# A change to a kernel

A Trainium2 kernel in Tile for eight cores. Each change is traced through the code before it is run; then its result is given, and at the end why.

## The inputs

From the reference program:

~~~python
D_MODEL = 2048
BATCH = 1
SEQ = 512
DEPTH = 1
MEM_LEN = 256
DA_HEADS = 4
DA_HEAD_DIM = 128
DA_V_DIM = 2 * DA_HEAD_DIM
RET_HEADS = 4
RET_QK_DIM = 128
RET_V_DIM = 256
MIX_WIDTH = DA_HEADS * DA_V_DIM + RET_HEADS * RET_V_DIM
COL_SIZES = (
    DA_HEADS * 2 * DA_HEAD_DIM,
    DA_HEADS * 2 * DA_HEAD_DIM,
    DA_HEADS * DA_V_DIM,
    RET_HEADS * RET_QK_DIM,
    RET_HEADS * RET_QK_DIM,
    RET_HEADS * RET_V_DIM,
    RET_HEADS * RET_V_DIM,
)
IN_COLS = sum(COL_SIZES)
XATTN_HEADS = 4
XATTN_HEAD_DIM = D_MODEL // XATTN_HEADS
D_FF = ((8 * D_MODEL + 3 * 256 - 1) // (3 * 256)) * 256
BLOCK = 128
CHUNK = 128
NORM_EPS = 1e-6
NEG_INF = -1e30
kernel_name = "hybrid_diffattn_retention_block"
_drawn_inputs = setup_float32
def setup_float32(seed: int = 0) -> dict:
    key = jax.random.key(0)
    ks = jax.random.split(key, 24)
    f32 = jnp.float32
    def w(k, shape, fan_in):
        return jax.random.normal(k, shape, f32) * fan_in ** -0.5
    def gain(k, shape):
        return 1.0 + 0.02 * jax.random.normal(k, shape, f32)
    return {
        "x": jax.random.normal(ks[0], (BATCH, SEQ, D_MODEL), f32),
        "mem": jax.random.normal(ks[1], (BATCH, MEM_LEN, D_MODEL), f32),
        "norm_mix_g": gain(ks[2], (DEPTH, D_MODEL)),
        "w_in": w(ks[3], (DEPTH, D_MODEL, IN_COLS), D_MODEL),
        "lambda_q1": 0.1 * jax.random.normal(ks[4], (DEPTH, DA_HEAD_DIM), f32),
        "lambda_k1": 0.1 * jax.random.normal(ks[5], (DEPTH, DA_HEAD_DIM), f32),
        "lambda_q2": 0.1 * jax.random.normal(ks[6], (DEPTH, DA_HEAD_DIM), f32),
        "lambda_k2": 0.1 * jax.random.normal(ks[7], (DEPTH, DA_HEAD_DIM), f32),
        "da_subln_g": gain(ks[8], (DEPTH, DA_V_DIM)),
        "w_o": w(ks[9], (DEPTH, MIX_WIDTH, D_MODEL), MIX_WIDTH),
        "norm_x_g": gain(ks[10], (DEPTH, D_MODEL)),
        "norm_mem_g": gain(ks[11], (DEPTH, D_MODEL)),
        "w_xq": w(ks[12], (DEPTH, D_MODEL, D_MODEL), D_MODEL),
        "w_xk": w(ks[13], (DEPTH, D_MODEL, D_MODEL), D_MODEL),
        "w_xv": w(ks[14], (DEPTH, D_MODEL, D_MODEL), D_MODEL),
        "w_xo": w(ks[15], (DEPTH, D_MODEL, D_MODEL), D_MODEL),
        "norm_ffn_g": gain(ks[16], (DEPTH, D_MODEL)),
        "w_gate": w(ks[17], (DEPTH, D_MODEL, D_FF), D_MODEL),
        "w_up": w(ks[18], (DEPTH, D_MODEL, D_FF), D_MODEL),
        "w_down": w(ks[19], (DEPTH, D_FF, D_MODEL), D_FF),
        "norm_f_g": gain(ks[20], (D_MODEL,)),
    }
def setup_float32(seed=0):
    import zlib
    import numpy as np
    out = dict(_drawn_inputs(seed))
    spreads = {}
    factors = {'lambda_q1': 6.996,
     'da_subln_g': 5.815,
     'norm_x_g': 8.0,
     'norm_mem_g': 8.0,
     'norm_ffn_g': 4.615,
     'norm_f_g': 2.872}
    for name, (base, spread) in spreads.items():
        noise = np.random.default_rng([zlib.crc32(name.encode()), seed]).standard_normal(out[name].shape)
        drawn = base * np.exp(spread * noise) if base else spread * noise
        out[name] = __import__('jax').numpy.asarray(drawn.astype(out[name].dtype))
    for name, factor in factors.items():
        out[name] = (out[name] * factor).astype(out[name].dtype)
    return out
def setup_inputs():
    return {k: jnp.asarray(v).astype(jnp.bfloat16) for k, v in setup_float32(0).items()}
~~~

## The kernel

This version passes the check below. Parts that the changes do not touch are left out, as marked.

~~~python
import math
import numpy as np
from concourse import mybir
import concourse.bass as bass
BF = mybir.dt.bfloat16
HF = mybir.dt.float16
F32 = mybir.dt.float32
I32 = mybir.dt.int32
ACT = mybir.ActivationFunctionType
ALU = mybir.AluOpType
AX = mybir.AxisListType
G8 = [list(range(8))]
C8 = ("core_a", "core_b", "hbm")
EPS = 1e-6
LAM_INIT = 0.8 - 0.6 * math.exp(-0.3 * 0)
def input_shard_spec():
    return {
        "w_o": (None, None, C8),
        "norm_x_g": (None, C8),
        "w_xq": (None, None, ("core_a", "core_b")),
        "w_xk": (None, None, ("core_a", "core_b")),
        "w_xv": (None, None, C8),
# ... lines 23 to 35 left out
    tab = np.zeros((8, 128, 1160), np.float32)
# ... lines 37 to 51 left out
def kernel(tc, ins, outs):
    nc = tc.nc
    V, S, P, T, Q = nc.vector, nc.scalar, nc.gpsimd, nc.tensor, nc.sync
# ... lines 55 to 57 left out
    pid = Q.partition_id()
    pid_a = S.partition_id()
    pid_t = T.partition_id()
    pid_v = V.partition_id()
    jt = (pid_t % 2) * 128
    jv = (pid_v % 2) * 128
    pairv = (pid_v // 2) * 2
    ET = mybir.EngineType
    with tc.sbuf_pool(name="sb", bufs=1) as sp, tc.sbuf_pool(name="wk", bufs=2) as wp, \
# ... lines 67 to 69 left out
        def big():
            return pp.tile([128, 512], F32, name="pb", tag="b")
        def fbank():
            return pf.tile([128, 512], F32, name="pfb", tag="f")
        def small(shape, dt):
            return pq.tile(shape, dt, name="pss", tag="s")
        def collective(srcs, dsts, pats, stream=None):
            with tc.collective(replica_groups=G8, shared_outs=[d for d in dsts], sems=1, stream=stream) as cc:
                (r,) = cc.sems
                tot = 0
                for s, d, pat in zip(srcs, dsts, pats):
                    tot += cc.remote_dma_broadcast_einops(d, s, remote_sem=r, repeat=pat)
                cc.wait_inc(r, tot, acquire=[d for d in dsts])
        xT = sp.tile([128, 16, 512], BF, name="xT", tag="C")
        xg = sp.tile([128, 16, 512], HF, name="xg", tag="U")
        W = sp.tile([128, 16, 768], BF, name="W", tag="A")
        xoT = sp.tile([128, 2, 512], BF, name="xoT")
        gm = sp.tile([128, 2, 16], BF, name="gm")
        wv = ins["w_in"][0].rearrange("(k p) c -> p k c", p=128)
        def load_w(eng, p, a, b):
            r, h = p // 4, p % 4
            for o, d, w in ((h * 256 + r * 5120, 0, 256), (1024 + h * 256 + r * (2560 - h * 128), 256, 128),
                            (1152 + h * 256 + r * (1920 - h * 128), 384, 128), (2048 + h * 256 + r * 2048, 512, 256)):
                eng.dma_start(out=W[:, a:b, d:d + w], in_=wv[:, a:b, bass.ds(o, w)])
        def load_x(a, b):
            Q.dma_start_transpose(out=xT[:, a:b, :], in_=x2d[:, a * 128:b * 128])
        lamr = sp.tile([1, 4, 128], BF, name="lamr")
        gsub = sp.tile([128, 2], BF, name="gsub")
        gxb = sp.tile([128, 4], BF, name="gxb")
        tab = sp.tile([128, 1024], F32, name="tab", tag="T2")
        biasT, decT = tab[:, 0:512], tab[:, 512:1024]
        idc = sp.tile([128, 136], F32, name="idc")
        idf, cst = idc[:, 0:128], idc[:, 128:136]
        load_x(0, 1)
        load_w(S, pid_a, 0, 1)
        Q.dma_start_transpose(out=gm[:, 0:1, :], in_=ins["norm_mix_g"][0].rearrange("(k p) -> k p", p=128))
        load_x(1, 2)
        load_w(S, pid_a, 1, 2)
        load_x(2, 4)
        load_w(Q, pid, 2, 4)
        load_x(4, 8)
        load_w(Q, pid, 4, 8)
        load_x(8, 16)
        load_w(Q, pid, 8, 12)
        load_w(Q, pid, 12, 16)
        for i, nm in enumerate(("lambda_q1", "lambda_k1", "lambda_q2", "lambda_k2")):
            P.dma_start(out=lamr[:, i, :], in_=ins[nm][0:1, :])
        P.dma_start(out=gsub[:], in_=ins["da_subln_g"][0].rearrange("(t p) -> p t", p=128))
        P.dma_start(out=gxb[:, 0:2], in_=ins["norm_x_g"][0].rearrange("(t p) -> p t", p=128))
        P.dma_start(out=gxb[:, 2:4], in_=ins["norm_ffn_g"][0].rearrange("(t p) -> p t", p=128))
        tabv = tab_d[bass.ds(pid * 128, 128), :]
        Q.dma_start(out=tab[:], in_=tabv[:, 0:1024])
        Q.dma_start(out=idc[:], in_=tabv[:, 1024:1160])
        memT = sp.tile([128, 16, 256], BF, name="memT", tag="G0")
        Q.dma_start_transpose(out=memT[:], in_=mem2d[:, :])
        Q.dma_start_transpose(out=gm[:, 1:2, :], in_=ins["norm_mem_g"][0].rearrange("(k p) -> k p", p=128))
        wvx = sp.tile([128, 16, 256], BF, name="wvx", tag="G1")
        Q.dma_start(out=wvx[:], in_=ins["w_xv"][0].rearrange("(k p) c -> p k c", p=128))
        wk = sp.tile([128, 16, 512], BF, name="wk", tag="D")
        wkv = ins["w_xk"][0].rearrange("(k p) c -> p k c", p=128)
        for a in (0, 8):
            Q.dma_start(out=wk[:, a:a + 8], in_=wkv[:, a:a + 8])
        WqT = sp.tile([128, 4, 2048], BF, name="WqT", tag="B")
        Q.dma_start_transpose(out=WqT[:], in_=ins["w_xq"][0])
        Q.dma_start_transpose(out=xoT[:], in_=x2d[:, bass.ds(pid * 256, 256)])
        wC = sp.tile([128, 2, 16, 256], BF, name="wC", tag="C")
        wo, wxo = wC[:, 0], wC[:, 1]
        paced = []
        def bulk(out, in_, depth=3):
            d = Q.dma_start(out=out, in_=in_)
            if len(paced) >= depth:
                tc.add_manual_dep(d.ins, paced[-depth].ins.name, mybir.DependencyInfo(
                    mybir.DependencyClass.Sync, mybir.DependencyReason.DATA), reason="prefetch depth")
            paced.append(d)
        for dst, nm in ((wo, "w_o"), (wxo, "w_xo")):
            src = ins[nm][0].rearrange("(k p) c -> p k c", p=128)
            for a in (0, 8):
                bulk(dst[:, a:a + 8], src[:, a:a + 8])
        ones = sp.tile([128, 128], F32, name="ones")
        V.memset(ones[:], 1.0)
        mean1 = sp.tile([128, 1], BF, name="mean1")
        V.memset(mean1[:], 1.0 / 2048.0)
        gmf = sp.tile([128, 2, 16], F32, name="gmf")
        V.tensor_copy(gmf[:, 0, :], gm[:, 0, :])
        def rsqrt(out, ms, w):
            m = wp.tile([128, 4], F32, name="nm", tag="nm")
            t = wp.tile([128, 4], F32, name="nt", tag="nt")
            m, t = m[:, 0:w], t[:, 0:w]
            V.tensor_scalar(m, ms, -0.5, -0.5 * EPS, ALU.mult, ALU.add)
            yield
            V.tensor_scalar(out.bitcast(I32), m.bitcast(I32), -0.5, 519526879.0, ALU.mult, ALU.add)
            yield
            for _ in range(2):
                if w == 1:
                    V.tensor_scalar(t, out, out, m, ALU.mult, ALU.mult)
                else:
                    V.tensor_tensor(t, out, out, ALU.mult)
                    yield
                    V.tensor_tensor(t, t, m, ALU.mult)
                yield
                V.scalar_tensor_tensor(out, t, 1.5, out, ALU.add, ALU.mult)
                yield
        def run(*gens):
            gens = list(gens)
            while gens:
                for g in list(gens):
                    try:
                        next(g)
                    except StopIteration:
                        gens.remove(g)
        def bcast(out, r, n, bank):
            dg = wp.tile([128, 4, 128], F32, name="dg", tag="bt", bufs=3)
            V.tensor_tensor(dg[:, 0:n], idf.unsqueeze(1).to_broadcast([128, n, 128]),
                            r.unsqueeze(2).to_broadcast([128, n, 128]), ALU.mult)
            for t in range(n):
                T.matmul(bank[:, t * 128:(t + 1) * 128], ones[:], dg[:, t], start=True, stop=True)
            S.copy(out, bank)
        pj = [big() for _ in range(4)] + [fbank() for _ in range(2)]
        acc = sp.tile([128, 2, 512], F32, name="acc", tag="T0")
        def square_group(src, width, a, n, col, first):
            sq = wp.tile([128, n, width], BF, name="sq", tag="rows", bufs=2)
# ... lines 191 to 207 left out
        def token_rms(ps, width, name):
            n = width // 128
            ms = sp.tile([128, n], F32, name="ms" + name)
            V.tensor_scalar(ms[:], ps[:], 1.0 / 2048.0, None, ALU.mult)
            r = sp.tile([128, n], F32, name="r" + name)
            run(rsqrt(r[:], ms[:], n))
            return r
        def scale_x(k):
            V.tensor_scalar(xg[:, k, :], xT[:, k, :], gmf[:, 0, k:k + 1], None, ALU.mult)
        def proj(k):
            for s in range(4):
                T.matmul(pj[s][:], W[:, k, s * 128:(s + 1) * 128], xg[:, k, :], start=(k == 0), stop=(k == 15))
            for t in range(4):
                T.matmul(pj[4 + t // 2][:, (t % 2) * 256:(t % 2) * 256 + 256], xg[:, k, t * 128:(t + 1) * 128],
                         W[:, k, 512:768], start=(k == 0 and t % 2 == 0), stop=(k == 15), skip_group_check=True)
        scale_x(0)
        proj(0)
        scale_x(1)
        proj(1)
        for k in (2, 3):
            scale_x(k)
        for k in (2, 3):
            proj(k)
        for k in range(4, 8):
            scale_x(k)
# ... lines 233 to 241 left out
        square_group(xT, 512, 12, 4, 0, False)
        proj(12)
        rx = token_rms(token_mean(512, 0), 512, "x")
        idh = sp.tile([128, 128], HF, name="idh")
        V.tensor_copy(idh[:], idf)
        gxf = sp.tile([128, 4], F32, name="gxf")
        V.tensor_copy(gxf[:], gxb[:])
        gda = sp.tile([128, 2], F32, name="gda")
        V.tensor_scalar(gda[:], gsub[:], cst[:, 3:4], None, ALU.mult)
        ltmp = sp.tile([1, 2, 128], F32, name="ltmp")
        ldot = sp.tile([1, 4], F32, name="ldot")
        for i in range(2):
            V.tensor_tensor_reduce(out=ltmp[:, i, :], in0=lamr[:, 2 * i, :], in1=lamr[:, 2 * i + 1, :],
                                   scale=1.0, scalar=0.0, op0=ALU.mult, op1=ALU.add, accum_out=ldot[:, i:i + 1])
        S.activation(ldot[:, 2:4], ldot[:, 0:2], ACT.Exp)
        lam1 = sp.tile([1, 1], F32, name="lam1")
        V.scalar_tensor_tensor(lam1[:], ldot[:, 2:3], LAM_INIT, ldot[:, 3:4], ALU.add, ALU.subtract)
        proj(13)
        lps = small([128, 1], F32)
        T.matmul(lps[:], ones[0:1, :], lam1[:], start=True, stop=True)
        coef = sp.tile([128, 2], F32, name="coef")
        V.tensor_copy(coef[:, 0:1], cst[:, 0:1])
        V.tensor_scalar(coef[:, 1:2], lps[:], cst[:, 4:5], None, ALU.mult)
        for k in range(14, 16):
            proj(k)
        rbx = sp.tile([128, 512], F32, name="rbx", tag="T5")
        bcast(rbx[:], rx, 4, small([128, 512], F32)[:])
        mg = memT[:].bitcast(HF)
        P.tensor_copy(gmf[:, 1, :], gm[:, 1, :])
        msq = [wp.tile([128, 8, 256], BF, name="msq%d" % g, tag="rows", bufs=2) for g in range(2)]
        for g in range(2):
            P.tensor_tensor(msq[g][:], memT[:, g * 8:g * 8 + 8, :], memT[:, g * 8:g * 8 + 8, :], ALU.mult)
            for k in range(g * 8, g * 8 + 8):
                P.tensor_scalar(mg[:, k, :], memT[:, k, :], gmf[:, 1, k:k + 1], None, ALU.mult)
        qk = sp.tile([128, 3, 512], HF, name="qk", tag="QK")
        q0, k0t, k1t = qk[:, 0], qk[:, 1], qk[:, 2]
        cv = sp.tile([128, 4, 512], HF, name="cv", tag="T3")
        c01 = cv[:, 0:2, :]
        vv = cv[:, 2:4, :].rearrange("p a (b f) -> p (a b) f", b=2)
        Fg = sp.tile([128, 2, 512], F32, name="Fg", tag="T1")
        def evacuate(hf):
            h = slice(hf * 256, hf * 256 + 256)
            V.scalar_tensor_tensor(k1t[:, h], pj[3][:, h], 128 ** -0.5, rbx[:, h], ALU.mult, ALU.mult)
            kr = wp.tile([128, 256], HF, name="kr", tag="on")
            S.activation(kr[:], k1t[:, h], ACT.Copy, scale=cst[:, 1:2])
            yield
            V.tensor_tensor(c01[:, 0, h], pj[0][:, h], rbx[:, h], ALU.mult)
            yield
            V.tensor_tensor(k0t[:, h], pj[2][:, h], rbx[:, h], ALU.mult)
            yield
            V.scalar_tensor_tensor(q0[:, h], c01[:, 0, h], cst[:, 2:3], kr[:], ALU.mult, ALU.add)
            yield
            V.tensor_tensor(c01[:, 1, h], pj[1][:, h], rbx[:, h], ALU.mult)
            yield
        def values(hf):
            for t in range(2 * hf, 2 * hf + 2):
                S.activation(vv[:, t, :], pj[4 + t // 2][:, (t % 2) * 256:(t % 2) * 256 + 256], ACT.Copy,
                             scale=rx[:, t:t + 1])
                yield
        ths = [None, None]
        def gate_tanh(hf):
            th = ths[hf] = wp.tile([128, 2, 256], HF, name="th", tag="th", bufs=1)
            S.activation(th[:], c01[:, :, hf * 256:hf * 256 + 256], ACT.Tanh, scale=0.5)
        def gate_mul(hf):
            h = slice(hf * 256, hf * 256 + 256)
            V.scalar_tensor_tensor(ths[hf][:], ths[hf][:], 1.0, c01[:, :, h], ALU.add, ALU.mult)
            for c in range(2):
                S.activation(Fg[:, c, h], ths[hf][:, c, :], ACT.Identity, scale=cst[:, 5:6], bias=gda[:, c:c + 1])
        xvT = sp.tile([128, 2, 256], BF, name="xvT")
        xvall = sp.tile([128, 8, 2, 256], BF, name="xvall", tag="G1")
        xkT = sp.tile([128, 4, 128], HF, name="xkT")
        M = sp.tile([128, 16, 128], HF, name="M", tag="M")
        N = sp.tile([128, 8, 256], BF, name="N", tag="N")
        rbm = sp.tile([128, 256], F32, name="rbm")
        def fill_rm():
            ps = small([128, 2], F32)
            for g in range(2):
                for k in range(8):
                    for t in range(2):
                        T.matmul(ps[:, t:t + 1], msq[g][:, k, t * 128:(t + 1) * 128], mean1[:],
                                 start=(g == 0 and k == 0 and t == 0), stop=(g == 1 and k == 7), skip_group_check=True)
                yield
            rm = sp.tile([128, 2], F32, name="rm")
            msm = sp.tile([128, 2], F32, name="msm")
            V.tensor_copy(msm[:], ps[:])
            run(rsqrt(rm[:], msm[:], 2))
            bcast(rbm[:], rm, 2, small([128, 256], F32)[:])
            yield
        def fill_xv():
            banks = [fbank(), fbank()]
            for c in range(2):
                for k in range(16):
                    T.matmul(banks[c][:, 0:256], wvx[:, k, c * 128:(c + 1) * 128], mg[:, k, :], start=(k == 0), stop=(k == 15))
                    if k % 4 == 3:
                        yield
            yield from fill_rm()
            for c in range(2):
                V.tensor_tensor(xvT[:, c, :], banks[c][:, 0:256], rbm[:], ALU.mult)
        def fill_xk():
            for c in range(4):
                ps = fbank()
                for k in range(16):
                    T.matmul(ps[:, 0:128], wk[:, k, c * 128:(c + 1) * 128], mg[:, k, bass.ds(jt, 128)],
                             start=(k == 0), stop=(k == 15))
                    if k % 8 == 7:
                        yield
                V.tensor_tensor(xkT[:, c, :], ps[:, 0:128], rbm[:, bass.ds(jv, 128)], ALU.mult)
        def fill_m():
            for g in range(4):
                ps = fbank()
                for d in range(4):
                    for c in range(4):
                        T.matmul(ps[:, d * 128:(d + 1) * 128], WqT[:, c, (g * 4 + d) * 128:(g * 4 + d + 1) * 128],
                                 xkT[:, c, :], start=(c == 0), stop=(c == 3))
                    if d % 2:
                        yield
                S.copy(M[:, g * 4:g * 4 + 4, :], ps[:].rearrange("p (d k) -> p d k", d=4))
        def fill_n():
            for h in range(4):
                for j in range(2):
                    ps = fbank()
                    for c in range(4):
                        T.matmul(ps[:, 0:256], xvall[:, 2 * h + c // 2, c % 2, j * 128:(j + 1) * 128],
                                 wxo[:, 4 * h + c, :], start=(c == 0), stop=(c == 3))
                    V.tensor_copy(N[:, 2 * h + j, :], ps[:, 0:256])
                    yield
        def chain(*gens):
            for g in gens:
                yield from g
        done = set()
        def mark(name):
            done.add(name)
            return
            yield
        fillers = chain(fill_xv(), mark("xv"), fill_xk(), fill_m(), mark("m"), fill_n(), mark("n"))
        def fill_to(name):
            while name not in done:
                next(fillers, None)
        def fill(n):
            for _ in range(n):
                next(fillers, None)
        mixed = [sp.tile([128, 2, 256], HF, name="mixed%d" % i) for i in range(2)]
        mixall = [sp.tile([128, 8, 2, 256], HF, name="mixall%d" % i, tag="G%d" % (2 + i)) for i in range(2)]
        hs = [dict() for _ in range(4)]
        def score(i):
            n = (i + 1) * 128
            qs = slice(i * 128, (i + 1) * 128)
            d = hs[i]
            if i < 2:
                b = small([128, 2, 256], F32)
                d["s"] = [b[:, 0, 0:n], b[:, 1, 0:n]]
            else:
                d["s"] = [big()[:, 0:n], big()[:, 0:n]]
            T.matmul(d["s"][0], q0[:, qs], k0t[:, 0:n], start=True, stop=True)
            T.matmul(d["s"][1], c01[:, 1, qs], k1t[:, 0:n], start=True, stop=True)
        def soft(i):
            n = (i + 1) * 128
            u0 = 384 - i * 128
            d = hs[i]
            st = d["st"] = wp.tile([128, 8], F32, name="st", tag="st")
            d["e"] = []
            for c in range(2):
                bt = wp.tile([128, 512], F32, name="bt", tag="bt", bufs=3)
                V.tensor_tensor_reduce(out=bt[:, 0:n], in0=d["s"][c], in1=biasT[:, u0:u0 + n], scale=-1.0,
                                       scalar=3.0e38, op0=ALU.add, op1=ALU.min, accum_out=st[:, c:c + 1])
                e = wp.tile([128, 512], HF, name="e%d" % c, tag="e%d" % c)
                S.activation(e[:, 0:n], bt[:, 0:n], ACT.Exp, bias=st[:, c:c + 1], scale=-1.0,
                             accum_out=st[:, 4 + c:5 + c])
                d["e"].append(e)
                yield
            td = d["td"] = wp.tile([128, 512], HF, name="td", tag="A")
            V.tensor_tensor(td[:, 0:n], d["s"][0], decT[:, u0:u0 + n], ALU.mult)
            yield
        def combine(i):
            d = hs[i]
            st = d["st"]
            V.reciprocal(st[:, 6:8], st[:, 4:6])
            yield
            V.tensor_tensor(st[:, 6:8], st[:, 6:8], coef[:], ALU.mult)
            yield
            dg = d["dg"] = wp.tile([128, 2, 128], HF, name="dgh", tag="dgh")
            for c in range(2):
                V.tensor_scalar(dg[:, c], idh[:], st[:, 6 + c:7 + c], None, ALU.mult)
                yield
        def flip(i):
            d = hs[i]
            pt = small([128, 4, 128], F32)
            for b in range(i + 1):
                bs = slice(b * 128, (b + 1) * 128)
                T.matmul(pt[:, b, :], d["td"][:, bs], idh[:], start=True, stop=False)
                for c in range(2):
                    T.matmul(pt[:, b, :], d["e"][c][:, bs], d["dg"][:, c], start=False, stop=(c == 1))
            AT = d["AT"] = wp.tile([128, 4, 128], HF, name="AT", tag="AT")
            S.copy(AT[:, 0:i + 1, :], pt[:, 0:i + 1, :])
        def weigh(i):
            d = hs[i]
            op = d["op"] = big()
            for b in range(i + 1):
                T.matmul(op[:, 0:256], d["AT"][:, b, :], vv[:, b, :], start=(b == 0), stop=(b == i))
            jk = wp.tile([128, 256], BF, name="jk", tag="jk", bufs=1)
            d["so"] = wp.tile([128, 2], F32, name="so", tag="so")
            S.activation(jk[:], op[:, 0:256], ACT.Square, scale=1.0 / 16.0, accum_out=d["so"][:, 0:1])
        def normal(i):
            so = hs[i]["so"]
            return rsqrt(so[:, 1:2], so[:, 0:1], 1)
        def finish_on(i):
            d = hs[i]
            on = d["on"] = wp.tile([128, 256], HF, name="on", tag="on")
            S.activation(on[:], d["op"][:, 0:256], ACT.Copy, scale=d["so"][:, 1:2])
        def finish_mix(i):
            on = hs[i]["on"]
            pm = small([128, 2, 128], HF)
            for c in range(2):
                T.transpose(pm[:, c, :], on[:, c * 128:(c + 1) * 128], idh[:])
            V.tensor_tensor(mixed[i // 2][:, :, (i % 2) * 128:(i % 2) * 128 + 128], pm[:],
                            Fg[:, :, i * 128:(i + 1) * 128], ALU.mult)
        def heads_out(hf):
            collective([mixed[hf][:]], [mixall[hf][:]], ["R p c f -> S p R c f"], stream=hf)
        run(evacuate(0), values(0))
        score(0)
        score(1)
        run(soft(0))
        gate_tanh(0)
        run(soft(1), combine(0))
        flip(0)
        run(evacuate(1))
        score(2)
        run(combine(1))
        weigh(0)
        flip(1)
        run(values(1))
        run(soft(2), normal(0))
        finish_on(0)
        weigh(1)
        score(3)
        run(combine(2))
        gate_mul(0)
        fill(1)
        finish_mix(0)
        run(soft(3), normal(1))
        flip(2)
        finish_on(1)
        gate_tanh(1)
        weigh(2)
        fill(1)
        run(combine(3), normal(2))
        finish_mix(1)
        heads_out(0)
        flip(3)
        gate_mul(1)
        finish_on(2)
        fill(1)
        weigh(3)
        finish_mix(2)
        fill(1)
        run(normal(3))
        finish_on(3)
        fill(2)
        finish_mix(3)
        heads_out(1)
        fill(8)
        fill_to("xv")
        collective([xvT[:]], [xvall[:]], ["R p c f -> S p R c f"])
        wgt = sp.tile([128, 16, 704], BF, name="wgt", tag="A")
        wup = sp.tile([128, 16, 704], BF, name="wup", tag="U")
        wgu = [wgt, wup]
        for a in range(0, 16, 2):
            for i, nm in enumerate(("w_gate", "w_up")):
                bulk(wgu[i][:, a:a + 2, :], ins[nm][0].rearrange("(k p) c -> p k c", p=128)[:, a:a + 2, :])
        gfb = sp.tile([128, 256], BF, name="gfb")
        Q.dma_start(out=gfb[:], in_=ins["norm_f_g"][:].partition_broadcast(128))
        x1 = sp.tile([128, 2, 512], F32, name="x1", tag="T0")
        x2 = sp.tile([128, 2, 512], F32, name="x2", tag="T1")
        x2b = sp.tile([128, 2, 512], BF, name="x2b", tag="T5")
        def hilo(pl, o, ms, n):
            V.tensor_copy(pl[:, o:o + n], ms)
            V.tensor_tensor(pl[:, o + n:o + 2 * n], ms, pl[:, o:o + n], ALU.subtract)
        def residual(hf, banks, res, xt, gcol, name, dt):
            ts = slice(hf * 256, hf * 256 + 256)
            pl = wp.tile([128, 516], dt, name="pl" + name, tag="pl")
            sq = wp.tile([128, 2, 256], BF, name="sq" + name, tag="rows", bufs=2)
# ... lines 523 to 527 left out
            for t in range(2):
                for c in range(2):
                    T.matmul(ps[:, t:t + 1], sq[:, c, t * 128:(t + 1) * 128], mean1[:], start=(c == 0), stop=(c == 1))
            hilo(pl, 512, ps[:], 2)
            return pl
        def half_stats(every, name):
            ms = wp.tile([128, 2], F32, name="hss" + name, tag="hss")
            V.tensor_reduce(ms[:], every[:, :, 512:516].rearrange("p r (h t) -> p t r h", h=2), AX.XY, ALU.add)
            r = sp.tile([128, 2], F32, name="hr" + name)
            run(rsqrt(r[:], ms[:], 2))
            return r
        x1all = [sp.tile([128, 8, 516], HF, name="x1all%d" % i, tag=("D" if i == 0 else "G0")) for i in range(2)]
        PTall = [sp.tile([128, 8, 256], HF, name="PTall%d" % i, tag="T%d" % (2 + i)) for i in range(2)]
        x2all = [sp.tile([128, 8, 516], BF, name="x2all%d" % i, tag=("G2" if i == 0 else "G0")) for i in range(2)]
        def out_proj(hf):
            banks = [big(), big()]
            for c in range(2):
                for k in range(16):
                    T.matmul(banks[c][:, 0:256], wo[:, k, c * 128:(c + 1) * 128], mixall[hf][:, k // 2, k % 2, :],
                             start=(k == 0), stop=(k == 15))
            pl = residual(hf, [b[:, 0:256] for b in banks], xoT, x1, 0, "a", HF)
            collective([pl[:]], [x1all[hf][:]], ["R p f -> S p R f"], stream=hf)
        cs = [dict() for _ in range(2)]
        def cross_scores(hf):
            d = cs[hf]
            ps = big()[:, 0:256].rearrange("p (t k) -> p t k", t=2)
            for t in range(2):
                for k in range(16):
                    T.matmul(ps[:, t, :], x1all[hf][:, k // 2, (k % 2) * 256 + t * 128:(k % 2) * 256 + t * 128 + 128],
                             M[:, k, :], start=(k == 0), stop=(k == 15))
            r1 = half_stats(x1all[hf], "a%d" % hf)
            rs = sp.tile([128, 2, 2], F32, name="rs%d" % hf)
            V.tensor_scalar(rs[:, 0, :], r1[:], 512 ** -0.5, None, ALU.mult)
            V.tensor_scalar(rs[:, 1, :], r1[:], -(512 ** -0.5), None, ALU.mult)
            sm = d["sm"] = sp.tile([128, 2, 2], F32, name="sm%d" % hf)
            nm = sp.tile([128, 2], F32, name="nm%d" % hf)
            V.tensor_reduce(nm[:], ps, AX.X, ALU.max)
            V.tensor_tensor(sm[:, 0, :], nm[:], rs[:, 1, :], ALU.mult)
            E = d["E"] = wp.tile([128, 2, 128], F32, name="E%d" % hf, tag="f1k", bufs=4)
            for t in range(2):
                S.activation(E[:, t, :], ps[:, t, :], ACT.Exp, bias=sm[:, 0, t:t + 1], scale=rs[:, 0, t:t + 1],
                             accum_out=sm[:, 1, t:t + 1])
            d["all"] = sp.tile([128, 8, 4], F32, name="small_all%d" % hf)
            collective([sm[:].rearrange("p a t -> p (a t)")], [d["all"][:]], ["R p f -> S p R f"], stream=hf)
        def cross_merge(hf):
            d = cs[hf]
            pr = sp.tile([128, 2, 4], F32, name="pr%d" % hf)
            V.tensor_copy(pr[:], d["all"][:, bass.ds(pairv, 2), :])
            mn = sp.tile([128, 2], F32, name="mn%d" % hf)
            V.tensor_tensor(mn[:], pr[:, 0, 0:2], pr[:, 1, 0:2], ALU.min)
            dm = sp.tile([128, 3, 2], F32, name="dm%d" % hf)
            for j in range(2):
                V.tensor_tensor(dm[:, j, :], mn[:], pr[:, j, 0:2], ALU.subtract)
            V.tensor_tensor(dm[:, 2, :], mn[:], d["sm"][:, 0, :], ALU.subtract)
            em = sp.tile([128, 3, 2], F32, name="em%d" % hf)
            S.activation(em[:], dm[:], ACT.Exp)
            V.tensor_tensor(em[:, 0:2, :], em[:, 0:2, :], pr[:, :, 2:4], ALU.mult)
            V.tensor_tensor(em[:, 0, :], em[:, 0, :], em[:, 1, :], ALU.add)
            V.reciprocal(em[:, 0, :], em[:, 0, :])
            V.tensor_tensor(em[:, 2, :], em[:, 2, :], em[:, 0, :], ALU.mult)
            Pn = sp.tile([128, 2, 128], HF, name="Pn%d" % hf)
            pt = small([128, 2, 128], HF)
            for t in range(2):
                V.tensor_scalar(Pn[:, t, :], d["E"][:, t, :], em[:, 2, t:t + 1], None, ALU.mult)
                T.transpose(pt[:, t, :], Pn[:, t, :], idh[:])
            PT = sp.tile([128, 2, 128], HF, name="PT%d" % hf)
            V.tensor_copy(PT[:], pt[:])
            collective([PT[:].rearrange("p t f -> p (t f)")], [PTall[hf][:]], ["R p f -> S p R f"], stream=hf)
        def cross_out(hf):
            ts = slice(hf * 256, hf * 256 + 256)
            banks = [big(), big()]
            for c in range(2):
                for k in range(8):
                    T.matmul(banks[c][:, 0:256], N[:, k, c * 128:(c + 1) * 128], PTall[hf][:, k, :],
                             start=(k == 0), stop=(k == 7))
            pl = residual(hf, [b[:, 0:256] for b in banks], x1, x2, 2, "b", BF)
            collective([pl[:]], [x2all[hf][:]], ["R p f -> S p R f"], stream=hf)
            V.tensor_copy(x2b[:, :, ts], x2[:, :, ts])
        out_proj(0)
        fill(2)
        out_proj(1)
        fill_to("m")
        cross_scores(0)
        fill(4)
        cross_merge(0)
        cross_scores(1)
        fill(4)
        cross_merge(1)
        fill_to("n")
        cross_out(0)
        cross_out(1)
        wdA = sp.tile([128, 32, 256], BF, name="wdA", tag="B")
        wdB = sp.tile([128, 12, 256], BF, name="wdB", tag="G1")
        def wd(k):
            return wdA[:, k, :] if k < 32 else wdB[:, k - 32, :]
        wdv = ins["w_down"][0].rearrange("(r q) c -> r q c", q=704)
        for r in range(8):
            src = wdv[r, 0:640, :].rearrange("(t p) c -> p t c", p=128)
            if r < 6:
                bulk(out=wdA[:, r * 5:r * 5 + 5, :], in_=src)
            elif r == 6:
                bulk(out=wdA[:, 30:32, :], in_=src[:, 0:2, :])
                bulk(out=wdB[:, 0:3, :], in_=src[:, 2:5, :])
            else:
                bulk(out=wdB[:, 3:8, :], in_=src)
        for r in range(8):
            bulk(out=wdB[(r % 2) * 64:(r % 2) * 64 + 64, 8 + r // 2, :], in_=wdv[r, 640:704, :])
        haD = sp.tile([128, 2, 8, 2, 256], BF, name="haD", tag="D")
        hC = sp.tile([128, 8192], BF, name="hC", tag="C")
        hG = sp.tile([128, 8, 2, 256], BF, name="hG", tag="G2")
# ... lines 638 to 640 left out
        hst = [sp.tile([64, 8, 256], BF, name="hst%d" % i, tag="G3") for i in range(2)]
        hpkt = sp.tile([128, 2, 4, 256], BF, name="hpkt", tag="N")
        rb2t = sp.tile([128, 2, 256], F32, name="rb2t", tag="QK")
        hpk = [hpkt[:, 0], hpkt[:, 1]]
        wgx = sp.tile([128, 16, 128], BF, name="wgx", tag="M")
        for i in range(2):
            P.tensor_copy(wgx[:, :, i * 64:(i + 1) * 64], wgu[i][:, :, 640:704])
        hid = [[wp.tile([128, 2, 256], BF, name="hid0", tag="hid", bufs=3), wp.tile([128, 2, 256], BF, name="hid1", tag="hid", bufs=3),
                wp.tile([128, 1, 256], BF, name="hidc", tag="hidc")] for _ in range(2)]
        hid2 = [wp.tile([64, 256], BF, name="hid2", tag="hid2") for _ in range(2)]
        def row_norm(hf):
            bcast(rb2t[:, hf], half_stats(x2all[hf], "b%d" % hf), 2, small([128, 256], F32)[:])
        def xk(hf, k):
            return x2all[hf][:, k // 2, (k % 2) * 256:(k % 2) * 256 + 256]
        def swiglu(pg, pu, rg, ru, n, dst):
            gs = wp.tile([n, 256], F32, name="gs", tag="f1k", bufs=4)
            us = wp.tile([n, 256], F32, name="us", tag="f1k", bufs=4)
            sg = wp.tile([n, 256], F32, name="sg", tag="f1k", bufs=4)
            V.tensor_tensor(gs[:], pg, rg, ALU.mult)
            S.activation(sg[:], gs[:], ACT.Tanh, scale=0.5)
            V.scalar_tensor_tensor(us[:], pu, 0.5, ru, ALU.mult, ALU.mult)
            V.scalar_tensor_tensor(sg[:], sg[:], 1.0, gs[:], ALU.add, ALU.mult)
            V.tensor_tensor(dst, sg[:], us[:], ALU.mult)
        def hidden(hf, t):
            banks = [big(), big()]
            for i in range(2):
                for k in range(16):
                    T.matmul(banks[i][:, 0:256], wgu[i][:, k, t * 128:(t + 1) * 128], xk(hf, k), start=(k == 0), stop=(k == 15))
            if hf == 0 and t == 0:
                row_norm(0)
            if hf == 0 and t == 3:
                row_norm(1)
            rb2 = rb2t[:, hf]
            swiglu(banks[0][:, 0:256], banks[1][:, 0:256], rb2, rb2, 128, hid[hf][t // 2][:, t % 2, :])
            if t == 1 or t == 3:
                collective([hid[hf][t // 2][:]], [hall[hf][t // 2]], ["R p c f -> S p R c f"])
        def hidden_last(hf):
            ph = big()
            for k in range(16):
                T.matmul(ph[:, 0:256], wgx[:, k, :], xk(hf, k), start=(k == 0), stop=(k == 15))
            rb2 = rb2t[:, hf]
            swiglu(ph[0:64, 0:256], ph[64:128, 0:256], rb2[0:64, :], rb2[64:128, :], 64, hid2[hf][:])
            collective([hid[hf][2][:], hid2[hf][:]], [hall[hf][2], hst[hf][:]], ["R p c f -> S p R c f", "R p f -> S p R f"])
        def repack(hf):
            for e in range(2):
                S.copy(hpk[hf][e * 64:(e + 1) * 64],
                       hst[hf][:].rearrange("p (i e) f -> p i e f", e=2)[:, :, e, :])
        for hf in range(2):
            for t in range(5):
                hidden(hf, t)
                if hf == 1 and t == 1:
                    repack(0)
            hidden_last(hf)
        x3 = [None] * 4
        def down(tt):
            hf, t = tt // 2, tt % 2
# ... lines 697 to 707 left out
            pl = wp.tile([128, 258], BF, name="plf", tag="plf")
            jk = wp.tile([128, 256], BF, name="jkf", tag="jk", bufs=1)
            fs = wp.tile([128, 1], F32, name="fs", tag="fs")
# ... lines 711 to 713 left out
            x3[tt] = wp.tile([128, 8, 258], BF, name="x3", tag="rows", bufs=2)
            collective([pl[:]], [x3[tt][:]], ["R p f -> S p R f"], stream=t)
        def store(tt):
            ss = wp.tile([128, 2], F32, name="fss", tag="fss")
            V.tensor_reduce(ss[:, 0:1], x3[tt][:, :, 256:258], AX.XY, ALU.add)
            run(rsqrt(ss[:, 1:2], ss[:, 0:1], 1))
            ot = sp.tile([128, 8, 256], BF, name="ot", tag="T0")
# ... lines 721 to 734 left out
~~~

## The check

Each version is built for the chip and then run in the instruction-level simulator with its race detector on. The run must end, and the outputs must be finite and agree with the reference within bounds. A version can fail by a data race, a semaphore race, a deadlock, NaN or inf, wrong values, a read of memory that it has not written, or a refusal by the build. The simulator fills memory that was never written with NaN and refuses most reads of bytes that still belong to an earlier tile. Tile gives a tile its slot at its first write; tiles of one tag take their slots in the order in which the code first writes them, while other ready work may be reordered; a deadlock over slots is found when the kernel is built.

## Change 1, to the kernel above

~~~diff
--- before.py
+++ after.py
@@ -96,7 +96,8 @@
         lamr = sp.tile([1, 4, 128], BF, name="lamr")
         gsub = sp.tile([128, 2], BF, name="gsub")
         gxb = sp.tile([128, 4], BF, name="gxb")
-        tab = sp.tile([128, 1024], F32, name="tab", tag="T2")
+        tcv = sp.tile([128, 2064], F32, name="tcv", tag="T2")
+        tab = tcv[:, 0:1024]
         biasT, decT = tab[:, 0:512], tab[:, 512:1024]
         idc = sp.tile([128, 136], F32, name="idc")
         idf, cst = idc[:, 0:128], idc[:, 128:136]
@@ -106,7 +107,7 @@
         load_x(1, 2)
         load_w(S, pid_a, 1, 2)
         load_x(2, 4)
-        load_w(Q, pid, 2, 4)
+        load_w(S, pid_a, 2, 4)
         load_x(4, 8)
         load_w(Q, pid, 4, 8)
         load_x(8, 16)
@@ -118,13 +119,11 @@
         P.dma_start(out=gxb[:, 0:2], in_=ins["norm_x_g"][0].rearrange("(t p) -> p t", p=128))
         P.dma_start(out=gxb[:, 2:4], in_=ins["norm_ffn_g"][0].rearrange("(t p) -> p t", p=128))
         tabv = tab_d[bass.ds(pid * 128, 128), :]
-        Q.dma_start(out=tab[:], in_=tabv[:, 0:1024])
+        Q.dma_start(out=tab, in_=tabv[:, 0:1024])
         Q.dma_start(out=idc[:], in_=tabv[:, 1024:1160])
         memT = sp.tile([128, 16, 256], BF, name="memT", tag="G0")
         Q.dma_start_transpose(out=memT[:], in_=mem2d[:, :])
         Q.dma_start_transpose(out=gm[:, 1:2, :], in_=ins["norm_mem_g"][0].rearrange("(k p) -> k p", p=128))
-        wvx = sp.tile([128, 16, 256], BF, name="wvx", tag="G1")
-        Q.dma_start(out=wvx[:], in_=ins["w_xv"][0].rearrange("(k p) c -> p k c", p=128))
         wk = sp.tile([128, 16, 512], BF, name="wk", tag="D")
         wkv = ins["w_xk"][0].rearrange("(k p) c -> p k c", p=128)
         for a in (0, 8):
@@ -134,6 +133,7 @@
         Q.dma_start_transpose(out=xoT[:], in_=x2d[:, bass.ds(pid * 256, 256)])
         wC = sp.tile([128, 2, 16, 256], BF, name="wC", tag="C")
         wo, wxo = wC[:, 0], wC[:, 1]
+        wvx = sp.tile([128, 16, 256], BF, name="wvx", tag="G1")
         paced = []
         def bulk(out, in_, depth=3):
             d = Q.dma_start(out=out, in_=in_)
@@ -141,7 +141,7 @@
                 tc.add_manual_dep(d.ins, paced[-depth].ins.name, mybir.DependencyInfo(
                     mybir.DependencyClass.Sync, mybir.DependencyReason.DATA), reason="prefetch depth")
             paced.append(d)
-        for dst, nm in ((wo, "w_o"), (wxo, "w_xo")):
+        for dst, nm in ((wo, "w_o"), (wvx, "w_xv"), (wxo, "w_xo")):
             src = ins[nm][0].rearrange("(k p) c -> p k c", p=128)
             for a in (0, 8):
                 bulk(dst[:, a:a + 8], src[:, a:a + 8])
@@ -220,6 +220,14 @@
             for t in range(4):
                 T.matmul(pj[4 + t // 2][:, (t % 2) * 256:(t % 2) * 256 + 256], xg[:, k, t * 128:(t + 1) * 128],
                          W[:, k, 512:768], start=(k == 0 and t % 2 == 0), stop=(k == 15), skip_group_check=True)
+        ltmp = sp.tile([1, 2, 128], F32, name="ltmp")
+        ldot = sp.tile([1, 4], F32, name="ldot")
+        for i in range(2):
+            V.tensor_tensor_reduce(out=ltmp[:, i, :], in0=lamr[:, 2 * i, :], in1=lamr[:, 2 * i + 1, :],
+                                   scale=1.0, scalar=0.0, op0=ALU.mult, op1=ALU.add, accum_out=ldot[:, i:i + 1])
+        S.activation(ldot[:, 2:4], ldot[:, 0:2], ACT.Exp)
+        lam1 = sp.tile([1, 1], F32, name="lam1")
+        V.scalar_tensor_tensor(lam1[:], ldot[:, 2:3], LAM_INIT, ldot[:, 3:4], ALU.add, ALU.subtract)
         scale_x(0)
         proj(0)
         scale_x(1)
@@ -248,34 +256,32 @@
         V.tensor_copy(gxf[:], gxb[:])
         gda = sp.tile([128, 2], F32, name="gda")
         V.tensor_scalar(gda[:], gsub[:], cst[:, 3:4], None, ALU.mult)
-        ltmp = sp.tile([1, 2, 128], F32, name="ltmp")
-        ldot = sp.tile([1, 4], F32, name="ldot")
-        for i in range(2):
-            V.tensor_tensor_reduce(out=ltmp[:, i, :], in0=lamr[:, 2 * i, :], in1=lamr[:, 2 * i + 1, :],
-                                   scale=1.0, scalar=0.0, op0=ALU.mult, op1=ALU.add, accum_out=ldot[:, i:i + 1])
-        S.activation(ldot[:, 2:4], ldot[:, 0:2], ACT.Exp)
-        lam1 = sp.tile([1, 1], F32, name="lam1")
-        V.scalar_tensor_tensor(lam1[:], ldot[:, 2:3], LAM_INIT, ldot[:, 3:4], ALU.add, ALU.subtract)
-        proj(13)
-        lps = small([128, 1], F32)
-        T.matmul(lps[:], ones[0:1, :], lam1[:], start=True, stop=True)
-        coef = sp.tile([128, 2], F32, name="coef")
-        V.tensor_copy(coef[:, 0:1], cst[:, 0:1])
-        V.tensor_scalar(coef[:, 1:2], lps[:], cst[:, 4:5], None, ALU.mult)
-        for k in range(14, 16):
+        mg = memT[:].bitcast(HF)
+        msq = [wp.tile([128, 8, 256], BF, name="msq%d" % g, tag="rows", bufs=2) for g in range(2)]
+        V.tensor_copy(gmf[:, 1, :], gm[:, 1, :])
+        for g in range(2):
+            S.activation(msq[g][:], memT[:, g * 8:g * 8 + 8, :], ACT.Square)
+            for k in range(g * 8, g * 8 + 8):
+                V.tensor_scalar(mg[:, k, :], memT[:, k, :], gmf[:, 1, k:k + 1], None, ALU.mult)
+        for k in range(13, 16):
             proj(k)
         rbx = sp.tile([128, 512], F32, name="rbx", tag="T5")
         bcast(rbx[:], rx, 4, small([128, 512], F32)[:])
-        mg = memT[:].bitcast(HF)
-        P.tensor_copy(gmf[:, 1, :], gm[:, 1, :])
-        msq = [wp.tile([128, 8, 256], BF, name="msq%d" % g, tag="rows", bufs=2) for g in range(2)]
+        lps = small([128, 3], F32)
+        T.matmul(lps[:, 0:1], ones[0:1, :], lam1[:], start=True, stop=True)
         for g in range(2):
-            P.tensor_tensor(msq[g][:], memT[:, g * 8:g * 8 + 8, :], memT[:, g * 8:g * 8 + 8, :], ALU.mult)
-            for k in range(g * 8, g * 8 + 8):
-                P.tensor_scalar(mg[:, k, :], memT[:, k, :], gmf[:, 1, k:k + 1], None, ALU.mult)
+            for k in range(8):
+                for t in range(2):
+                    T.matmul(lps[:, 1 + t:2 + t], msq[g][:, k, t * 128:(t + 1) * 128], mean1[:],
+                             start=(g == 0 and k == 0 and t == 0), stop=(g == 1 and k == 7), skip_group_check=True)
+        coef = sp.tile([128, 2], F32, name="coef")
+        V.tensor_copy(coef[:, 0:1], cst[:, 0:1])
+        V.tensor_scalar(coef[:, 1:2], lps[:, 0:1], cst[:, 4:5], None, ALU.mult)
+        msm = sp.tile([128, 2], F32, name="msm")
+        V.tensor_copy(msm[:], lps[:, 1:3])
         qk = sp.tile([128, 3, 512], HF, name="qk", tag="QK")
         q0, k0t, k1t = qk[:, 0], qk[:, 1], qk[:, 2]
-        cv = sp.tile([128, 4, 512], HF, name="cv", tag="T3")
+        cv = tcv[:, 1024:2048].bitcast(HF).rearrange("p (a f) -> p a f", a=4)
         c01 = cv[:, 0:2, :]
         vv = cv[:, 2:4, :].rearrange("p a (b f) -> p (a b) f", b=2)
         Fg = sp.tile([128, 2, 512], F32, name="Fg", tag="T1")
@@ -313,18 +319,9 @@
         M = sp.tile([128, 16, 128], HF, name="M", tag="M")
         N = sp.tile([128, 8, 256], BF, name="N", tag="N")
         rbm = sp.tile([128, 256], F32, name="rbm")
-        def fill_rm():
-            ps = small([128, 2], F32)
-            for g in range(2):
-                for k in range(8):
-                    for t in range(2):
-                        T.matmul(ps[:, t:t + 1], msq[g][:, k, t * 128:(t + 1) * 128], mean1[:],
-                                 start=(g == 0 and k == 0 and t == 0), stop=(g == 1 and k == 7), skip_group_check=True)
-                yield
+        def mem_rms():
             rm = sp.tile([128, 2], F32, name="rm")
-            msm = sp.tile([128, 2], F32, name="msm")
-            V.tensor_copy(msm[:], ps[:])
-            run(rsqrt(rm[:], msm[:], 2))
+            yield from rsqrt(rm[:], msm[:], 2)
             bcast(rbm[:], rm, 2, small([128, 256], F32)[:])
             yield
         def fill_xv():
@@ -334,18 +331,17 @@
                     T.matmul(banks[c][:, 0:256], wvx[:, k, c * 128:(c + 1) * 128], mg[:, k, :], start=(k == 0), stop=(k == 15))
                     if k % 4 == 3:
                         yield
-            yield from fill_rm()
             for c in range(2):
                 V.tensor_tensor(xvT[:, c, :], banks[c][:, 0:256], rbm[:], ALU.mult)
         def fill_xk():
+            ps = fbank()[:].rearrange("p (c k) -> p c k", c=4)
             for c in range(4):
-                ps = fbank()
                 for k in range(16):
-                    T.matmul(ps[:, 0:128], wk[:, k, c * 128:(c + 1) * 128], mg[:, k, bass.ds(jt, 128)],
+                    T.matmul(ps[:, c, :], wk[:, k, c * 128:(c + 1) * 128], mg[:, k, bass.ds(jt, 128)],
                              start=(k == 0), stop=(k == 15))
                     if k % 8 == 7:
                         yield
-                V.tensor_tensor(xkT[:, c, :], ps[:, 0:128], rbm[:, bass.ds(jv, 128)], ALU.mult)
+            V.tensor_tensor(xkT[:], ps, rbm[:, bass.ds(jv, 128)].unsqueeze(1).to_broadcast([128, 4, 128]), ALU.mult)
         def fill_m():
             for g in range(4):
                 ps = fbank()
@@ -373,7 +369,7 @@
             done.add(name)
             return
             yield
-        fillers = chain(fill_xv(), mark("xv"), fill_xk(), fill_m(), mark("m"), fill_n(), mark("n"))
+        fillers = chain(fill_xk(), mark("xk"), fill_m(), mark("m"), fill_xv(), mark("xv"), fill_n(), mark("n"))
         def fill_to(name):
             while name not in done:
                 next(fillers, None)
@@ -460,48 +456,48 @@
         run(evacuate(0), values(0))
         score(0)
         score(1)
+        run(evacuate(1), mem_rms())
+        gate_tanh(0)
         run(soft(0))
-        gate_tanh(0)
+        score(2)
         run(soft(1), combine(0))
         flip(0)
-        run(evacuate(1))
-        score(2)
-        run(combine(1))
+        fill(1)
         weigh(0)
+        gate_mul(0)
+        run(soft(2), combine(1))
         flip(1)
         run(values(1))
-        run(soft(2), normal(0))
-        finish_on(0)
+        fill(1)
         weigh(1)
         score(3)
-        run(combine(2))
-        gate_mul(0)
+        run(normal(0), combine(2))
+        finish_on(0)
+        fill(1)
+        flip(2)
+        run(soft(3), normal(1))
         fill(1)
         finish_mix(0)
-        run(soft(3), normal(1))
-        flip(2)
         finish_on(1)
+        weigh(2)
         gate_tanh(1)
-        weigh(2)
         fill(1)
-        run(combine(3), normal(2))
         finish_mix(1)
         heads_out(0)
+        gate_mul(1)
+        run(normal(2), combine(3))
+        fill(1)
         flip(3)
-        gate_mul(1)
         finish_on(2)
         fill(1)
         weigh(3)
         finish_mix(2)
+        run(normal(3))
+        fill(2)
+        finish_on(3)
         fill(1)
-        run(normal(3))
-        finish_on(3)
-        fill(2)
         finish_mix(3)
         heads_out(1)
-        fill(8)
-        fill_to("xv")
-        collective([xvT[:]], [xvall[:]], ["R p c f -> S p R c f"])
         wgt = sp.tile([128, 16, 704], BF, name="wgt", tag="A")
         wup = sp.tile([128, 16, 704], BF, name="wup", tag="U")
         wgu = [wgt, wup]
@@ -536,8 +532,9 @@
             r = sp.tile([128, 2], F32, name="hr" + name)
             run(rsqrt(r[:], ms[:], 2))
             return r
-        x1all = [sp.tile([128, 8, 516], HF, name="x1all%d" % i, tag=("D" if i == 0 else "G0")) for i in range(2)]
-        PTall = [sp.tile([128, 8, 256], HF, name="PTall%d" % i, tag="T%d" % (2 + i)) for i in range(2)]
+        x1all = [sp.tile([128, 8, 516], HF, name="x1all%d" % i, tag=("T2" if i == 0 else "G0")) for i in range(2)]
+        PTt = sp.tile([128, 2, 8, 256], HF, name="PTt", tag="D")
+        PTall = [PTt[:, i] for i in range(2)]
         x2all = [sp.tile([128, 8, 516], BF, name="x2all%d" % i, tag=("G2" if i == 0 else "G0")) for i in range(2)]
         def out_proj(hf):
             banks = [big(), big()]
@@ -603,15 +600,18 @@
             pl = residual(hf, [b[:, 0:256] for b in banks], x1, x2, 2, "b", BF)
             collective([pl[:]], [x2all[hf][:]], ["R p f -> S p R f"], stream=hf)
             V.tensor_copy(x2b[:, :, ts], x2[:, :, ts])
+        fill_to("xk")
+        fill(4)
         out_proj(0)
-        fill(2)
+        fill_to("m")
         out_proj(1)
-        fill_to("m")
+        fill_to("xv")
+        collective([xvT[:]], [xvall[:]], ["R p c f -> S p R c f"])
         cross_scores(0)
-        fill(4)
+        cross_scores(1)
+        fill(3)
         cross_merge(0)
-        cross_scores(1)
-        fill(4)
+        fill(3)
         cross_merge(1)
         fill_to("n")
         cross_out(0)
@@ -620,18 +620,6 @@
         wdB = sp.tile([128, 12, 256], BF, name="wdB", tag="G1")
         def wd(k):
             return wdA[:, k, :] if k < 32 else wdB[:, k - 32, :]
-        wdv = ins["w_down"][0].rearrange("(r q) c -> r q c", q=704)
-        for r in range(8):
-            src = wdv[r, 0:640, :].rearrange("(t p) c -> p t c", p=128)
-            if r < 6:
-                bulk(out=wdA[:, r * 5:r * 5 + 5, :], in_=src)
-            elif r == 6:
-                bulk(out=wdA[:, 30:32, :], in_=src[:, 0:2, :])
-                bulk(out=wdB[:, 0:3, :], in_=src[:, 2:5, :])
-            else:
-                bulk(out=wdB[:, 3:8, :], in_=src)
-        for r in range(8):
-            bulk(out=wdB[(r % 2) * 64:(r % 2) * 64 + 64, 8 + r // 2, :], in_=wdv[r, 640:704, :])
         haD = sp.tile([128, 2, 8, 2, 256], BF, name="haD", tag="D")
         hC = sp.tile([128, 8192], BF, name="hC", tag="C")
         hG = sp.tile([128, 8, 2, 256], BF, name="hG", tag="G2")
@@ -648,6 +636,22 @@
         hid = [[wp.tile([128, 2, 256], BF, name="hid0", tag="hid", bufs=3), wp.tile([128, 2, 256], BF, name="hid1", tag="hid", bufs=3),
                 wp.tile([128, 1, 256], BF, name="hidc", tag="hidc")] for _ in range(2)]
         hid2 = [wp.tile([64, 256], BF, name="hid2", tag="hid2") for _ in range(2)]
+        def load_down(after):
+            paced.append(after)
+            paced.append(after)
+            paced.append(after)
+            wdv = ins["w_down"][0].rearrange("(r q) c -> r q c", q=704)
+            for r in range(8):
+                src = wdv[r, 0:640, :].rearrange("(t p) c -> p t c", p=128)
+                if r < 6:
+                    bulk(out=wdA[:, r * 5:r * 5 + 5, :], in_=src)
+                elif r == 6:
+                    bulk(out=wdA[:, 30:32, :], in_=src[:, 0:2, :])
+                    bulk(out=wdB[:, 0:3, :], in_=src[:, 2:5, :])
+                else:
+                    bulk(out=wdB[:, 3:8, :], in_=src)
+            for r in range(8):
+                bulk(out=wdB[(r % 2) * 64:(r % 2) * 64 + 64, 8 + r // 2, :], in_=wdv[r, 640:704, :])
         def row_norm(hf):
             bcast(rb2t[:, hf], half_stats(x2all[hf], "b%d" % hf), 2, small([128, 256], F32)[:])
         def xk(hf, k):
@@ -661,11 +665,12 @@
             V.scalar_tensor_tensor(us[:], pu, 0.5, ru, ALU.mult, ALU.mult)
             V.scalar_tensor_tensor(sg[:], sg[:], 1.0, gs[:], ALU.add, ALU.mult)
             V.tensor_tensor(dst, sg[:], us[:], ALU.mult)
+        last_mm = [None]
         def hidden(hf, t):
             banks = [big(), big()]
             for i in range(2):
                 for k in range(16):
-                    T.matmul(banks[i][:, 0:256], wgu[i][:, k, t * 128:(t + 1) * 128], xk(hf, k), start=(k == 0), stop=(k == 15))
+                    last_mm[0] = T.matmul(banks[i][:, 0:256], wgu[i][:, k, t * 128:(t + 1) * 128], xk(hf, k), start=(k == 0), stop=(k == 15))
             if hf == 0 and t == 0:
                 row_norm(0)
             if hf == 0 and t == 3:
@@ -688,6 +693,8 @@
         for hf in range(2):
             for t in range(5):
                 hidden(hf, t)
+                if hf == 0 and t == 0:
+                    load_down(last_mm[0])
                 if hf == 1 and t == 1:
                     repack(0)
             hidden_last(hf)
~~~

### Trace

1. The hunks, in order.
- `tcv` [128, 2064] F32, tag T2, replaces `tab`; `tab` becomes its columns 0:1024.
- `load_w` for k 2..3 moves from the Q queue to the S queue, with `pid_a`.
- `wvx` (G1) leaves its own DMA and joins `bulk`, between `w_o` and `w_xo`.
- The lambda block moves ahead of `scale_x(0)`.
- Mem scaling moves from P to V, and its squares go to S (`msq`, tag "rows").
- `lps` grows to 3 columns and takes the mem mean squares; `msm` is copied from it.
- `cv` moves into `tcv` columns 1024:2048; T3 disappears.
- `fill_rm` becomes `mem_rms`; `fill_xk` uses one f bank for four groups.
- The filler chain becomes xk, m, xv, n. The attention schedule is reordered.
- The `xvall` collective moves after `out_proj(1)`.
- `x1all[0]` moves from D to T2; `PTt` (D) replaces the two `PTall` tiles.
- The `w_down` loads move into `load_down`, after hidden(0,0)'s matmuls.

2. `tcv` and T2. Is the view the right size? Columns 1024:2048 of F32 are 1024 words, or 2048 HF, which is 4 x 512: matches `a=4`. The tile is 2064*4 = 8256 bytes, and `x1all[0]` is 8*516*2 = 8256. T2 rises from 4096 to 8256 while T3 (4096) goes, so growth is about 64 bytes. Columns 2048:2064 are never read. `x1all[0]` needs `tcv` released; its last readers are `gate_mul(1)`, `soft(3)` and `weigh(3)`, all written before `out_proj(0)`, and none of them needs `x1all`. Closed.

3. `load_w(S, pid_a, 2, 4)`: `pid_a` comes from `S.partition_id()`, so the register matches the queue. Lambda block: `lamr` is filled by the four P DMAs written earlier, and its operands are [1, n] SBUF rows. Mem scaling: does V overwrite `memT` before S has squared it? `mg` is a bitcast of the same tile, so `V.tensor_scalar(mg[:, k, :], memT[:, k, :], ...)` follows the S read in code and gets a WAR edge. `gmf[:, 1, :]` is written by V first.

4. `lps`. The lambda matmul writes column 0 with `start=True, stop=True`. The first stats matmul (g=0, k=0, t=0) starts again in the same bank. Is column 0 lost? The Trainium skill's PSUM page says that `first_mm` clears bits over the 2 KiB bank and leaves the data, so column 0 keeps its value. Column 2's first matmul has `start=False` and finds its bit clear, so it overwrites; k=7 of g=1 ends the sums. The lambda matmul precedes the stats on one engine and the pair shares a tensor and a bank, so queue order holds. The V reads of `lps` come after in code.

5. Small banks and "bt". The number of small banks is on an omitted line; take two, the tightest reading that the two live score banks allow. In order: rbx bank X, `lps` Y, score(0) X, score(1) Y, mem bank. The mem bank is written in code before `soft(0)`, which must free X. Can `soft(0)` proceed without it? Tag "bt" has 3 slots: the rbx diagonal, the mem diagonal (waiting on its matmul), soft(0) c=0, then soft(0) c=1 in the rbx slot. `soft(0)`'s V reads of X therefore finish, X frees and the mem matmul runs; soft(1) c=0 then takes the mem diagonal's slot. No cycle.

6. f banks. `fill_xk` takes one bank. pj[4] is fully read by `values(0)` before the first `fill(1)`; pj[5] is read by `values(1)`, and `fill_m` takes its bank only later. In `fill_xk` the group c=1 starts after c=0 has ended, so the bit clear costs nothing. The one V multiply reads 4 x 128 F32, exactly one bank, with a broadcast SBUF second input: one PSUM input, which is legal. `rbm` is written in `mem_rms`, before the fillers.

7. Filler count. `fill_xk` yields 8 times, `fill_m` 8, `fill_xv` 8. The attention section makes eight single calls and one `fill(2)`, so 10 calls. Call 9 evacuates `xkT`, adds "xk" and goes straight into `fill_m`, since `mark` has an unreachable `yield`. Call 10 is the second yield of m. `fill(4)` gives calls 11 to 14. `fill_to("m")` makes calls 15, 16 and 17; call 17 copies M's last group, adds "m" and issues `fill_xv` c=0, k=0..3 before yielding.

8. G0. `out_proj(1)` first writes `x1all[1]` in code while most `fill_xv` reads of `mg` are still to come. Does that lock? The collective waits for `memT` to be released; the remaining `fill_xv` matmuls need only `wvx`, `mg` and f banks, and none needs that collective. They are ready work that may be reordered ahead, so this resolves.

9. `fill_to("xv")`. Calls 18 to 24 are yields 2 to 8 of `fill_xv`; the last is c=1, k=15. At that point "xv" is not in `done`, so call 25 is made. It leaves the c loop, runs `V.tensor_tensor(xvT[:, c, :], ...)`, then `mark("xv")`, which returns without yielding. What does `chain` do next? `for g in gens: yield from g` enters `fill_n` in the same call. There h=0, j=0 issues `T.matmul(ps[:, 0:256], xvall[:, 2 * h + c // 2, c % 2, ...], wxo[...])` for c=0..3, reading `xvall[:, 0..1, 0..1, 0:128]`, then copies to `N[:, 0, :]` and yields. Only now does the `while` test see "xv".

10. Who has written `xvall` by then? Its only writer is `collective([xvT[:]], [xvall[:]], ...)`, on the line after `fill_to("xv")`. So four matmuls that read it precede the first write in code. In the version before, "xv" was followed by `fill_xk`, which reads no `xvall`, so the same overrun was harmless. Dependencies follow code order, hence no RAW edge can make these matmuls wait; the collective would instead be the later write. `xvall` has had no first write and so no slot; G1 still belongs to `wvx`. The read is of memory never written or another tile's, on every schedule and on all cores.

11. Remaining places. `PTt`: the D order is `wk`, `PTt`, `haD`, and `wk`'s readers end at call 9. Halves 0 and 1 of `PTt` are 8 x 256 HF each, matching the pattern. `load_down`: three copies of `after` make `paced[-3]` the hidden(0,0) matmul for the first three DMAs and a DMA afterwards; the matmul does not need `w_down`. WqT (B) and `xvall` (G1) are finished by then. `cross_scores(0)` and `(1)` use separate tiles. `down` and `residual` are partly left out and nothing here rests on them.

12. Weighing. Everything else closes; step 9's overrun is certain. It would show as a read of an unwritten tile, at build or at run. A lesser possibility is that the builder reports it as a slot deadlock, because the read has no address and the write follows the read; NaN reaching N is another. The forecast is a read of memory never written.

Verdict before the run: it reads memory that it has not written, or goes out of bounds (chance of passing: 4 in 100).

### Result

The version read memory that it had not written, or went out of bounds.

~~~text
concourse.bass_interp.WorkerFailure: Worker process crashed during simulation: 1 (exit code 1), 2 (exit code 1), 3 (exit code 1), 4 (exit code 1), 5 (exit code 1), 6 (exit code 1), 7 (exit code 1), 8 (exit code 1)
Worker 1 raised RuntimeError: Attempt to read data for sbuf tensor xvall_464 (id: 48) accessed memory that's potentially conflicting with
- wvx_178 (line 136, id: 20)
(The other workers' errors are in this exception's `raised`, and on stderr.)
~~~

## Trying a fix

Step 9 found this fault: call 25 runs past `mark("xv")` into `fill_n`, whose matmuls read `xvall_464` (id 48) before its collective is traced, while `wvx_178` (id 20, line 136) still has G1. A pause at the head of `fill_n` lets that collective come first.

~~~diff
--- before.py
+++ after.py
@@ -354,4 +354,5 @@
                 S.copy(M[:, g * 4:g * 4 + 4, :], ps[:].rearrange("p (d k) -> p d k", d=4))
         def fill_n():
+            yield
             for h in range(4):
                 for j in range(2):
~~~

Call 25 now ends at the new `yield`, so the collective is traced before any read of `xvall`; it waits for `wvx` to be released, and the `fill_n` matmuls wait for it. The two `fill(3)` calls issue six of the eight groups and `fill_to("n")` the last two, before `cross_out(0)`. No tile is added. The remaining risk is a race or deadlock in the new order of collectives or in `load_down`, hidden so far. Chance of passing: 87 in 100.

The patched version passed the check.

The run confirms the pause at the head of `fill_n`; the patched version was not run on a chip. The patch cures the fault: no explicit wait is written, but the tracing order moves, so that the `fill_n` matmuls get the wait for the collective that was missing. The first `fill_n` group leaves the span before `cross_scores(0)` for the first `fill(3)`. `mark` still runs on into the next generator, harmlessly after "xk" and "m", and could be mended there. No run tested `load_down` alone.

## Why change 1 failed

Dependencies follow the order in which the code issues the accesses, as Tile records them, and `cc.wait_inc` holds this core's later reads and writes of the buffers in `acquire`, not its earlier ones. A read issued before the collective therefore does not wait for it. That a tile gets its slot at its first write comes from the stated rules of the check.

On a chip (not run) the matmuls would likewise not wait for the collective and `N[:, 0, :]` would be built from other data, so the harm is real.

The trace in hindsight. The forecast was right. Step 9 decided it, and the recount agrees with step 7: 10 calls in attention, 17 at "m", 25 at "xv".

Step 11 is false in "`wk`'s readers end at call 9": the last `wk` matmul, c=3 and k=15, runs in call 8, and call 9 evacuates the bank and goes on into `fill_m`, neither of which reads `wk`. Step 12's "the read has no address" is false: the build finished and the read fell on bytes that still belonged to another tile.

That also settles step 10's alternative between unwritten memory and another tile's bytes. The patched version settles step 8's G0 doubt, since `out_proj(1)` still precedes most `mg` reads of `fill_xv` there. Step 5 took two small banks as a guess, because the count is on an omitted line.

To carry over. When chained generators that issue instructions are reordered, run the call that sets a completion flag through to its next reached `yield`, and check that nothing it issues reads data whose write the code issues only after the waiting loop returns.
